# A change to a kernel

A Trainium2 kernel in raw Bass. Each change is traced through the code before it is run; then its result is given, and at the end why.

## The inputs

From the reference program:

~~~python
D_MODEL = 1024
BATCH = 1
SEQ = 2048
DEPTH = 2
N_META = 16
BLOCK = 128
ROPE_THETA = 10000.0
NORM_EPS = 1e-6
NEG_INF = -1e30
A_HEADS = 16
A_KV_HEADS = 2
A_HEAD_DIM = D_MODEL // A_HEADS
A_GROUP = A_HEADS // A_KV_HEADS
A_WINDOW = 128
A_Q_W = A_HEADS * A_HEAD_DIM
A_KV_W = A_KV_HEADS * A_HEAD_DIM
A_QKV = A_Q_W + 2 * A_KV_W
B_HEADS = 16
B_NOPE = 64
B_ROPE = 32
B_V = 64
B_Q_RANK = D_MODEL // 4
B_KV_RANK = D_MODEL // 8
B_IN = B_Q_RANK + B_KV_RANK + B_ROPE
N_GROUPS = 4
EXPERTS_PER_GROUP = 8
N_EXPERTS = N_GROUPS * EXPERTS_PER_GROUP
TOP_K = 2
D_EXPERT = D_MODEL // 4
MOE_BLOCK = 128
N_A_LAYERS = (DEPTH + 1) // 2
N_B_LAYERS = DEPTH // 2
kernel_name = "hybrid_swa_sink_mla_hier_moe_meta"
_drawn_inputs = setup_inputs
def setup_inputs(seed: int = 0) -> dict:
    key = jax.random.key(seed)
    ks = iter(jax.random.split(key, 32))
    f32 = jnp.float32
    def nrm(shape):
        return jax.random.normal(next(ks), shape, f32)
    def dense(shape, fan_in):
        return nrm(shape) * (fan_in ** -0.5)
    def gain(shape):
        return 1.0 + 0.02 * nrm(shape)
    return {
        "x": nrm((BATCH, SEQ, D_MODEL)),
        "meta_tokens": nrm((N_META, D_MODEL)),
        "attn_norm": gain((DEPTH, D_MODEL)),
        "ffn_norm": gain((DEPTH, D_MODEL)),
        "final_norm": gain((D_MODEL,)),
        "a_w_qkv": dense((N_A_LAYERS, D_MODEL, A_QKV), D_MODEL),
        "a_b_qkv": 0.02 * nrm((N_A_LAYERS, A_QKV)),
        "a_sinks": 0.5 * nrm((N_A_LAYERS, A_HEADS)),
        "a_w_o": dense((N_A_LAYERS, A_Q_W, D_MODEL), A_Q_W),
        "a_b_o": 0.02 * nrm((N_A_LAYERS, D_MODEL)),
        "b_w_in": dense((N_B_LAYERS, D_MODEL, B_IN), D_MODEL),
        "b_q_norm": gain((N_B_LAYERS, B_Q_RANK)),
        "b_kv_norm": gain((N_B_LAYERS, B_KV_RANK)),
        "b_w_uq": dense((N_B_LAYERS, B_Q_RANK, B_HEADS * (B_NOPE + B_ROPE)), B_Q_RANK),
        "b_w_ukv": dense((N_B_LAYERS, B_KV_RANK, B_HEADS * (B_NOPE + B_V)), B_KV_RANK),
        "b_w_o": dense((N_B_LAYERS, B_HEADS * B_V, D_MODEL), B_HEADS * B_V),
        "moe_w_group": dense((DEPTH, D_MODEL, N_GROUPS), D_MODEL),
        "moe_b_group": 0.01 * nrm((DEPTH, N_GROUPS)),
        "moe_w_router": dense((DEPTH, D_MODEL, N_EXPERTS), D_MODEL),
        "moe_b_router": 0.01 * nrm((DEPTH, N_EXPERTS)),
        "moe_w_gate": dense((DEPTH, N_EXPERTS, D_MODEL, D_EXPERT), D_MODEL),
        "moe_w_up": dense((DEPTH, N_EXPERTS, D_MODEL, D_EXPERT), D_MODEL),
        "moe_w_down": dense((DEPTH, N_EXPERTS, D_EXPERT, D_MODEL), D_EXPERT),
    }
def setup_inputs(seed=0):
    import zlib
    import numpy as np
    out = dict(_drawn_inputs(seed))
    spreads = {}
    factors = {'final_norm': 2.877,
     'a_sinks': 6.854,
     'b_q_norm': 5.696,
     'b_kv_norm': 6.176,
     'moe_b_group': 3.599}
    for name, (base, spread) in spreads.items():
        noise = np.random.default_rng([zlib.crc32(name.encode()), seed]).standard_normal(out[name].shape)
        drawn = base * np.exp(spread * noise) if base else spread * noise
        out[name] = __import__('jax').numpy.asarray(drawn.astype(out[name].dtype))
    for name, factor in factors.items():
        out[name] = (out[name] * factor).astype(out[name].dtype)
    return out
~~~

## The kernel

This version passes the check below. Parts that the changes do not touch are left out, as marked.

~~~python
import math
from contextlib import ExitStack
import concourse.bass as bass
import numpy as np
from concourse import mybir
F32 = mybir.dt.float32
F32R = mybir.dt.float32r
BF16 = mybir.dt.bfloat16
I32 = mybir.dt.int32
U32 = mybir.dt.uint32
ALU = mybir.AluOpType
ACT = mybir.ActivationFunctionType
# ... lines 13 to 17 left out
META = 16
NT = 1 + SEQ // P
# ... lines 20 to 22 left out
HEADS, HD = 16, 64
QW, KVW = HEADS * HD, 2 * HD
# ... lines 25 to 32 left out
GROUPS, PER, EXPERTS = 4, 8, 32
# ... lines 34 to 66 left out
def over_steps(eng, first, last, loop_from, loop_to, body, unroll=2):
    for c in range(first, loop_from):
# ... lines 69 to 75 left out
class Space:
    def __init__(self, nc, ctx, tag):
        self.nc, self.ctx, self.tag, self.taken = nc, ctx, tag, []
        ctx.callback(self.release)
    def release(self):
        self.nc.clear_and_free_semaphores(self.taken)
# ... lines 82 to 86 left out
    def sem(self, name):
        self.taken.append(self.nc.alloc_semaphore(f"{self.tag}_{name}"))
        return self.taken[-1]
# ... lines 90 to 99 left out
def attention_a(nc, io, dram):
    with ExitStack() as ctx:
# ... lines 102 to 149 left out
        consts, early = s.sem("consts"), s.sem("early")
# ... lines 151 to 186 left out
        with nc.Block() as block:
            @block.sync
            def _(sp):
                sp.dma_start(ident[:, :], io["ident"]).then_inc(early, 16)
                sp.dma_start(gcol[:, :], io["gain_a"]).then_inc(early, 16)
# ... lines 192 to 220 left out
                for k in range(4):
                    for g in range(2):
                        at = META * (2 * k + g)
                        sp.dma_start(vmeta[at:at + META, k, HD * g:HD * g + HD], v[0:META, 0, HD * g:HD * g + HD]).then_inc(vm_ready, 16)
# ... lines 225 to 280 left out
            def _(act):
# ... lines 282 to 309 left out
                def job(p, k):
# ... lines 311 to 317 left out
                act.wait_ge(early, 32)
# ... lines 319 to 324 left out
                for k in range(PAIRS):
                    job(-1, k)
                    if k == 5:
                        square(2)
                for q in range(NP + 3):
# ... lines 330 to 336 left out
                    job(n, k)
# ... lines 338 to 363 left out
            def _(dve):
# ... lines 365 to 380 left out
                def job(p, k):
# ... lines 382 to 404 left out
                dve.wait_ge(early, 32)
# ... lines 406 to 416 left out
                for k in range(2, 8, 2):
                    job(-2, k)
                for k in range(PAIRS):
                    job(-1, k)
                for q in range(NP + 4):
# ... lines 422 to 438 left out
                    job(n, k)
# ... lines 440 to 455 left out
            def _(pe):
                pe.wait_ge(early, 32)
# ... lines 458 to 500 left out
                def job(p, k):
# ... lines 502 to 517 left out
                for p in (-2, -1):
                    for k in range(PAIRS):
                        job(p, k)
                for q in range(NP + 4):
# ... lines 522 to 535 left out
                    job(n, k)
# ... lines 537 to 574 left out
def project_and_route(nc, io, dram, keep, layer):
    with ExitStack() as ctx:
        s = Space(nc, ctx, f"pr{layer}")
        first = layer == 0
# ... lines 579 to 619 left out
        both = s.sb("both", [P, 2, EXPERTS], BF16)
# ... lines 621 to 632 left out
        NCONST = 9 if first else 8
        w_in = s.sems("w_in", 4)
        w_high, w_split = s.sem("w_high"), s.sem("w_split")
        NCLEAR = 4 if first else 1
# ... lines 637 to 663 left out
        with nc.Block() as block:
            @block.sync
            def _(sp):
                sp.dma_start(o[:, 0, :], dram["oT"][0:P, :]).then_inc(o_in[0], 16)
                for c in range(DC):
                    if c >= 4:
                        sp.wait_ge(w_split, c - 3)
                    if first:
                        for g in range(2):
                            at = QW // 2 * g + HD * c
                            sp.dma_start(wo[HD * g:HD * g + HD, c % 4, :], io["a_w_o"][0, at:at + HD, :]).then_inc(w_in[c % 4], 16)
# ... lines 675 to 687 left out
                if first:
# ... lines 689 to 694 left out
                def load(i):
# ... lines 696 to 701 left out
                    if not first:
# ... lines 703 to 723 left out
            def _(pool):
# ... lines 725 to 739 left out
                def step(i):
                    if i.turn is None and i.c == 0 and first:
# ... lines 742 to 748 left out
                    if i.back(-1).live() and first:
# ... lines 750 to 761 left out
            def _(act):
# ... lines 763 to 771 left out
                for c in range(DC):
                    act.wait_ge(w_in[c % 4], 16 * (2 if first else 1) * (c // 4 + 1))
# ... lines 774 to 797 left out
            def _(dve):
# ... lines 799 to 812 left out
                def route(j):
# ... lines 814 to 848 left out
                    nc.vector.tensor_tensor(both[:, j.slot, :], hot[:, j.slot, 0, :], hot[:, j.slot, 1, :], ALU.add).then_inc(chosen, 1)
# ... lines 850 to 873 left out
                def step(i):
# ... lines 875 to 885 left out
                    if i.live():
                        for b in range(2):
                            dve.wait_ge(projected, i.count(2, 1 + b))
                            if b == 0:
                                if first:
# ... lines 891 to 909 left out
            def _(pe):
# ... lines 911 to 930 left out
                def step(i):
# ... lines 932 to 945 left out
                    if k.live():
# ... lines 947 to 949 left out
                        nc.tensor.matmul(RK[:, 0:EXPERTS], tri[:, 0:P], both[:, k.slot, :], start=True, stop=True)
                        nc.tensor.matmul(RK[:, EXPERTS:2 * EXPERTS], tri[:, P:2 * P], both[:, k.slot, :], start=True, stop=True).then_inc(ranked, 1)
# ... lines 952 to 984 left out
        U = s.ps("U", [P, 2, 512])
# ... lines 986 to 1205 left out
def combine_and_project_b(nc, io, dram, keep):
    with ExitStack() as ctx:
# ... lines 1208 to 1270 left out
        with nc.Block() as block:
# ... lines 1272 to 1475 left out
            def _(pe):
                pe.wait_ge(consts, 16 * NCONST)
                def step(i):
# ... lines 1479 to 1490 left out
                        for cc in range(DC):
                            last = nc.tensor.matmul(B[:, 2, 0:B_IN], xT[:, cc, :], win[:, cc, :], start=(cc == 0), stop=(cc == DC - 1))
                        last.then_inc(latent, 1)
                    j = i.back(1)
                    if j.live():
                        pe.wait_ge(cn_ready, j.count(1, 1))
                        pe.wait_ge(kpe_ready, j.count(1, 1))
                        if j.after(2):
                            pe.wait_ge(qT_act, j.back(2).count(2, 1))
                        for cc in range(3):
                            nc.tensor.transpose(B[:, 3, P * cc:P * cc + P], cn[:, j.slot, P * cc:P * cc + P], ident[:, :])
                        nc.tensor.transpose(B[0:ROPE, 3, 3 * P:4 * P], kpe[:, j.slot, :], ident[:, :]).then_inc(cflipped, 1)
                        pe.wait_ge(cT_ready, j.count(1, 1))
                        for b in range(2):
                            if j.after(2):
                                pe.wait_ge(qT_act if b else qT_dve, j.back(2).count(2, 2 if b else 1))
                            for cc in range(4):
                                at = P * (4 * b + cc)
                                last = nc.tensor.matmul(B[:, 4 + b, P * cc:P * cc + P], wuk[:, at:at + P], cT[:, 2, :], start=True, stop=True)
                            last.then_inc(kp, 1)
                        for b in range(2):
                            if j.after(2):
                                if b == 0:
                                    pe.wait_ge(qT_dve, j.back(2).count(2, 2))
                                else:
                                    pe.wait_ge(v_dve, j.back(1).count(1, 1))
                            elif j.after(1) and b == 1:
                                pe.wait_ge(v_dve, 1)
                            last = nc.tensor.matmul(B[:, 6 + b, :], cT[:, 2, :], wuv[:, 512 * b:512 * b + 512], start=True, stop=True)
                            last.then_inc(vp, 1)
                        for b in range(3):
                            if b == 0:
                                pe.wait_ge(x_act, i.count(1, 1) if i.live() else NT)
                            if b == 1:
                                pe.wait_ge(x_dve, i.count(1, 1) if i.live() else NT)
                            if b == 2:
                                pe.wait_ge(c_ready, i.count(1, 1) if i.live() else NT)
                            for cc in range(2):
                                last = nc.tensor.matmul(B[:, b, :], cT[:, cc, :], wuq[:, cc, 512 * b:512 * b + 512], start=(cc == 0), stop=(cc == 1))
                            last.then_inc(qp, 1)
                    k = i.back(2)
                    if k.live():
                        pe.wait_ge(roped, k.count(1, 1))
                        for a in range(4):
                            if j.live():
                                pe.wait_ge((cT_ready, k_act, k_dve, v_act)[a], j.count(1, 1))
                            else:
                                pe.wait_ge((qT_act, qT_dve)[a % 2], k.count(2, -1 + a // 2))
                            for hh in range(4):
                                n = 4 * a + hh
                                last = nc.tensor.transpose(B[0:QD, 3 + a, P * hh:P * hh + P], q[:, k.slot, QD * n:QD * n + QD], ident[:, :])
                            last.then_inc(qflipped, 1)
                over_steps(pe, 0, 2 + NT, 4, NT - 1, step, unroll=4)
def attention_b(nc, io, dram):
    PAIRS = HEADS // 2
    CK = 4
    NG = (NT - 1) // 4
    RING = 4
    def tiles_of(g):
        return range(4 * g + 1, 4 * g + 5)
    def chunks_of(t):
        pieces = [(0, META)] + [(META + P * (b - 1), P) for b in range(1, t + 1)]
        return [(pieces[c][0], sum(n for _, n in pieces[c:c + CK])) for c in range(0, t + 1, CK)]
    units = []
    for p in range(PAIRS):
        for g in range(NG):
            units += [(p, g, b) for b in [*range(1, 4 * g + 5), 0]]
        units.append((p, NG, 0))
    NU = len(units)
    PU = NU // PAIRS
    opens = {(p, g): U for U, (p, g, b) in reversed(list(enumerate(units)))}
    closes = {(p, g): U for U, (p, g, b) in enumerate(units)}
    def on_dve(U):
        p, g, b = units[U]
        return 0 < g < NG and b > 0 and (U - opens[p, g]) % 5 in (1, 3)
    scans = []
    for p in range(PAIRS):
        for g in range(NG):
            for t in ([0] if g == 0 else []) + list(tiles_of(g)):
                scans += [(p, g, h, t, c) for c in range(len(chunks_of(t))) for h in range(2)]
# ... lines 1571 to 1577 stand in the diff
            if taken == len(scans) or scans[taken][:2] != scan[:2]:
                p, g = scan[:2]
                at = work[U] if U < 0 else work[U + 1]
                at.append(("reduce", p, g))
# ... lines 1582 to 1588 stand in the diff
    index = {job: j for j, (U, job) in enumerate(jobs)}
    shifts = [job for U, job in jobs if job[0] == "shift"]
    shift_count = {job[1:]: k + 1 for k, job in enumerate(shifts)}
    def pv_count(U):
        return sum(1 for _, g, _ in units[:U + 1] if g < NG)
    pv_counts = [pv_count(U) for U in range(NU)]
    dve_adds = [sum(1 for V in range(U + 1) if on_dve(V)) for U in range(NU)]
    pool_adds = [sum(1 for V in range(U + 1) if units[V][1] < NG and not on_dve(V)) for U in range(NU)]
    with ExitStack() as ctx:
        s = Space(nc, ctx, "ab")
        ident = s.sb("ident", [P, P])
        identb = s.sb("identb", [P, P], BF16)
        mask = s.sb("mask", [P, P], BF16)
        maskT = s.sb("maskT", [P, P], BF16)
        ones = s.sb("ones", [P, HD])
        q_hi, q_lo = s.sb("q_hi", [QD + 1, 2, 2, ROWS], F32R), s.sb("q_lo", [QD, 2, 2, ROWS], F32R)
        k_hi, k_lo = s.sb("k_hi", [QD + 1, 2, 2, KEYS], F32R), s.sb("k_lo", [QD, 2, 2, KEYS], F32R)
        v = s.sb("v", [P, 2, 2, NT, HD])
        pT = s.sb("pT", [P, RING, 2, 512])
        acc = s.sb("acc", [P, 2, 2, 512])
        acc2 = s.sb("acc2", [P, 2, 2, 512])
        mx = s.sb("mx", [P, 2, NT, NG + 1])
        m = s.sb("m", [P, 2, NT])
        den = s.sb("den", [P, 512])
        o = s.sb("o", [P, 2, 512])
        o0 = s.sb("o0", [P, P])
        S = s.ps("S", [P, 2, 2, 512])
        O = s.ps("O", [P, 2, 512])
        W = s.ps("W", [P, 2, 512])
        consts = s.sem("consts")
        cleared = s.sem("cleared")
        raw_in = s.sems("raw_in", 2)
        v_in = s.sems("v_in", 2)
        high, low = s.sem("high"), s.sem("low")
        filled, emptied = s.sem("filled"), s.sem("emptied")
        m_ready = s.sem("m_ready")
        shifted = s.sem("shifted")
        scored = s.sem("scored")
        exped = s.sem("exped")
        summed = s.sem("summed")
        added_dve, added_pool = s.sem("added_dve"), s.sem("added_pool")
        merged = s.sem("merged")
        o_ready = s.sem("o_ready")
        o_out = s.sems("o_out", 2)
        o0_ready = s.sem("o0_ready")
        o0_out = s.sem("o0_out")
        def first_tile(U):
            p, g, b = units[U]
            return 0 if g == NG else max(4 * g + 1, b)
        def width(U):
            p, g, b = units[U]
            return P if g == NG else P * (4 * g + 5 - first_tile(U))
        def depth(U):
            return P if units[U][2] > 0 else META
        def raw_count(p):
            return 16 * (6 + 4 * (p // 2))
        def split_piece(p, i):
            g, kind, h = i // 4, i // 2 % 2, i % 2
            if kind == 0:
                cols = slice(P * (4 * g + 1) if g else 0, P * (4 * g + 5))
                return q_hi[0:QD, p % 2, h, cols], q_lo[0:QD, p % 2, h, cols]
            cols = slice(META + 512 * g if g else 0, META + 512 * (g + 1))
            r = QD if p < 2 else HD
            return k_hi[0:r, p % 2, h, cols], k_lo[0:r, p % 2, h, cols]
        with nc.Block() as block:
            @block.sync
            def _(sp):
                def load(p):
                    b = p % 2
                    if p >= 2:
                        sp.wait_ge(scored, PU * (p - 1))
                    for h in range(2):
                        sp.dma_start(k_lo[0:HD, b, h, :].bitcast(F32), dram["kT"][2 * p + h]).then_inc(raw_in[b], 16)
                        if p < 2:
                            sp.dma_start(k_lo[HD:QD, b, h, :].bitcast(F32), dram["kpeT"]).then_inc(raw_in[b], 16)
                        sp.dma_start(q_lo[:, b, h, :].bitcast(F32), dram["qT"][2 * p + h]).then_inc(raw_in[b], 16)
                    if p >= 2:
                        sp.wait_ge(summed, pv_counts[PU * (p - 1) - 1])
                        sp.wait_ge(filled, index["early", p - 2, NG] + 1)
                    for h in range(2):
# ... lines 1669 to 1676 left out
                for U in range(-1, NU + 8):
                    if U >= PU and U % PU == 0 and U // PU + 1 < PAIRS:
                        load(U // PU + 1)
                    for kind, p, *at in work[U]:
                        if kind == "divide":
                            g = at[0]
                            sp.wait_ge(o_ready, NG * p + g + 1)
                            sp.dma_start(oT[:, 4 * g + 1:4 * g + 5, P * p:P * p + P],
                                         o[:, g % 2, :].rearrange("r (n t) -> r n t", t=P)).then_inc(o_out[g % 2], 16)
                        if kind == "early":
                            sp.wait_ge(o0_ready, p + 1)
                            sp.dma_start(oT[:, 0, P * p:P * p + P], o0[:, :]).then_inc(o0_out, 16)
                for b in range(2):
                    sp.wait_ge(o_out[b], 16 * PAIRS * NG // 2)
                sp.wait_ge(o0_out, 16 * PAIRS)
            @block.gpsimd
            def _(pool):
# ... lines 1694 to 1705 left out
                def add(U):
                    p, g, b = units[U]
                    G, n, r = (NG * p + g) % 2, width(U), depth(U)
                    pool.wait_ge(exped, U + 1)
                    to = acc[0:r, G, :, 512 - n:512]
                    if U == opens[p, g]:
                        if NG * p + g >= 2:
                            before = (p, g - 2) if g >= 2 else (p - 1, g + 2)
                            pool.wait_ge(filled, index[("divide", *before)] + 1)
# ... lines 1715 to 1727 left out
                for U in range(NU):
                    p, u = divmod(U, PU)
                    if units[U][1] < NG and not on_dve(U):
                        add(U)
                    if p == 0 and u in (0, 1, 2, 3, 5, 6, 7, 8, 14, 15, 16, 17):
                        lower(0, 4 + (0, 1, 2, 3, 5, 6, 7, 8, 14, 15, 16, 17).index(u))
# ... lines 1734 to 1736 left out
            def _(act):
# ... lines 1738 to 1743 left out
                for U in range(NU):
# ... lines 1745 to 1747 left out
                    if U >= RING:
                        V = U - RING
                        if units[V][1] == NG:
                            act.wait_ge(filled, index["early", units[V][0], NG] + 1)
# ... lines 1752 to 1762 left out
            def _(dve):
                dve.wait_ge(cleared, 1)
                def scan(j, p, g, h, t, c):
                    n = chunks_of(t)[c][1]
                    dve.wait_ge(filled, j + 1)
                    nc.vector.reduce_max(mx[:, h, t, c:c + 1], W[:, j % 2, 0:n], AX.X).then_inc(emptied, 1)
# ... lines 1769 to 1774 left out
                def shift(j, p, g, h):
                    dve.wait_ge(filled, j + 1)
                    if g == NG:
                        for k in range(2):
                            last = nc.vector.tensor_scalar(q_hi[QD:QD + 1, p % 2, k, 0:P], W[QD:QD + 1, j % 2, P * k:P * k + P], -1.0, None, ALU.mult)
                            if k == 0:
                                last.then_inc(shifted, 1)
                    else:
                        last = nc.vector.tensor_scalar(q_hi[QD:QD + 1, p % 2, h, P * (4 * g + 1):P * (4 * g + 5)], W[QD:QD + 1, j % 2, :], -1.0, None,
                                                       ALU.mult)
                        last.then_inc(shifted, 1)
                    dve.drain().then_inc(emptied, 1)
                def divide(j, p, g):
                    G = NG * p + g
                    dve.wait_ge(filled, j + 1)
                    dve.wait_ge(summed, pv_counts[closes[p, g]])
                    if G >= 2:
                        dve.wait_ge(o_out[g % 2], 16 * (G // 2))
                    nc.vector.reciprocal(den[:, :], W[:, j % 2, :]).then_inc(emptied, 1)
                    dve.drain()
                    nc.vector.tensor_tensor(o[:, g % 2, :], O[:, g % 2, :], den[:, :], ALU.mult).then_inc(o_ready, 1)
                def early(j, p):
                    dve.wait_ge(filled, j + 1)
                    if p >= 1:
                        dve.wait_ge(o0_out, 16 * p)
                    nc.vector.reciprocal(den[:, 0:P], W[:, j % 2, P:2 * P])
                    dve.drain()
                    nc.vector.tensor_tensor(o0[:, :], W[:, j % 2, 0:P], den[:, 0:P], ALU.mult).then_inc(o0_ready, 1)
                    dve.drain().then_inc(emptied, 1)
                def add(U):
                    p, g, b = units[U]
                    G, n = (NG * p + g) % 2, width(U)
                    dve.wait_ge(exped, U + 1)
                    to = acc2[:, G, :, 512 - n:512]
                    if U == opens[p, g] + 1:
                        if NG * p + g >= 2:
                            dve.wait_ge(merged, NG * p + g - 1)
# ... lines 1812 to 1815 left out
                for U in range(-1, NU + 8):
                    for job in work[U]:
                        kind, *at = job
                        if kind == "scan":
                            scan(index[job], *at)
                        if kind == "reduce":
                            reduce(*at)
                        if kind == "shift":
                            shift(index[job], *at)
                        if kind == "divide":
                            divide(index[job], *at)
                        if kind == "early":
                            early(index[job], at[0])
                    if 1 <= U <= NU and on_dve(U - 1):
                        add(U - 1)
            @block.tensor
            def _(pe):
                pe.wait_ge(consts, 16 * 4)
                pe.wait_ge(cleared, 1)
                def score(U):
                    p, g, b = units[U]
                    n, at = width(U), P * first_tile(U)
                    kb = slice(META + P * (b - 1), META + P * b) if b else slice(0, P)
                    if U == opens[p, g]:
                        pe.wait_ge(low, 16 * p + 4 * (g % NG + 1))
                        pe.wait_ge(shifted, shift_count[p, g, 0 if g == NG else 1])
                    if U >= 2:
                        pe.wait_ge(exped, U - 1)
                    diagonal = g == NG or b >= 4 * g + 1
                    for h in range(2):
                        to, qs = S[:, U % 2, h, 0:n], slice(at, at + n)
                        nc.tensor.matmul(to, k_hi[:, p % 2, h, kb], q_hi[:, p % 2, h, qs], start=True, stop=False)
                        nc.tensor.matmul(to, k_hi[0:QD, p % 2, h, kb], q_lo[:, p % 2, h, qs], start=False, stop=False)
                        last = nc.tensor.matmul(to, k_lo[:, p % 2, h, kb], q_hi[0:QD, p % 2, h, qs], start=False, stop=not diagonal)
                        if diagonal:
                            last = nc.tensor.matmul(S[:, U % 2, h, 0:P], identb[:, :], maskT[:, :], start=False, stop=True)
                    last.then_inc(scored, 1)
                def room(j):
                    if j >= 2:
                        pe.wait_ge(emptied, j - 1)
                def scan(j, p, g, h, t, c):
                    lo, n = chunks_of(t)[c]
                    pe.wait_ge(high, 16 * p + 4 * (g + 1))
                    room(j)
                    diagonal = c == len(chunks_of(t)) - 1
                    last = nc.tensor.matmul(W[:, j % 2, 0:n], q_hi[0:QD, p % 2, h, P * t:P * t + P], k_hi[0:QD, p % 2, h, lo:lo + n],
                                            start=True, stop=not diagonal)
                    if diagonal:
                        d = min(P, n)
                        last = nc.tensor.matmul(W[:, j % 2, n - d:n], identb[:, :], mask[:, 0:d], start=False, stop=True)
                    last.then_inc(filled, 1)
                def shift(j, p, g, h):
                    pe.wait_ge(m_ready, NG * p + g % NG + 1)
                    room(j)
                    for k in range(2 if g == NG else 4):
                        one = m[:, k, 0:1] if g == NG else m[:, h, 4 * g + 1 + k:4 * g + 2 + k]
                        last = nc.tensor.transpose(W[:, j % 2, P * k:P * k + P], one.to_broadcast([P, P]), ident[:, :])
                    last.then_inc(filled, 1)
                def divide(j, p, g):
                    G = NG * p + g
                    pe.wait_ge(merged, G + 1)
                    room(j)
                    for h in range(2):
                        last = nc.tensor.matmul(W[HD * h:HD * h + HD, j % 2, :], ones[:, :], acc[:, G % 2, h, :], start=True, stop=True)
                    last.then_inc(filled, 1)
                def early(j, p):
                    U = closes[p, NG]
                    pe.wait_ge(exped, U + 1)
                    pe.wait_ge(v_in[p % 2], 32 * (p // 2 + 1))
                    room(j)
                    for h in range(2):
                        weights = pT[0:META, U % RING, h, 0:P]
                        nc.tensor.matmul(W[HD * h:HD * h + HD, j % 2, 0:P], v[0:META, p % 2, h, 0, :], weights, start=True, stop=True)
                        last = nc.tensor.matmul(W[HD * h:HD * h + HD, j % 2, P:2 * P], ones[0:META, :], weights, start=True, stop=True)
                    last.then_inc(filled, 1)
                def attend(U):
                    p, g, b = units[U]
                    n, r, G = width(U), depth(U), NG * p + g
                    pe.wait_ge(exped, U + 1)
                    if U == opens[p, g]:
                        pe.wait_ge(v_in[p % 2], 32 * (p // 2 + 1))
                        if G >= 2:
                            pe.wait_ge(o_ready, G - 1)
                    for h in range(2):
# ... lines 1900 to 1920 stand in the diff
        return nc.values_load(counts[0:1, at], min_val=0, max_val=2 * KEYS)
    with nc.If(count(slice(EXPERTS, EXPERTS + 1)) > 0):
        with nc.Fori(0, EXPERTS) as e:
            n = count(bass.ds(e, 1))
            with nc.If(n > CAP):
                with nc.Fori(0, OVER) as b:
                    with nc.If(n > b * P + CAP):
                        expert_block(nc, io, dram, layer, e, e * STRIDE + b * P + CAP)
def expert_block(nc, io, dram, layer, e, start):
    with ExitStack() as ctx:
        s = Space(nc, ctx, f"eb{layer}")
        ident = s.sb("ident", [P, P])
        wg = s.sb("wg", [P, DC, FE])
        wu = s.sb("wu", [P, DC, FE])
        wd = s.sb("wd", [P, FC, D])
        slot = s.sb("slot", [P, 2], I32)
        x = s.sb("x", [P, D])
        xT = s.sb("xT", [P, DC, P])
        act_g = s.sb("act_g", [P, FC, P])
        hT = s.sb("hT", [P, FC, P])
        y = s.sb("y", [P, D])
        T = s.ps("T", [P, 2, 512])
        G = s.ps("G", [P, 512])
        U = s.ps("U", [P, 512])
        Y = s.ps("Y", [P, 2, 512])
        ident_in, slot_in, gu_in, d_in, x_in = (s.sem(n) for n in ("ident_in", "slot_in", "gu_in", "d_in", "x_in"))
        flipped, copied, gated, silued, h_ready, downed, y_ready, y_out = (
            s.sem(n) for n in ("flipped", "copied", "gated", "silued", "h_ready", "downed", "y_ready", "y_out"))
        def of_expert(t):
            return t[bass.ds(e, 1)].rearrange("a p n -> (a p) n")
        with nc.Block() as block:
            @block.sync
            def _(sp):
                sp.dma_start(slot[:, :], dram["slot"][bass.ds(start, P), :]).then_inc(slot_in, 16)
                sp.dma_start(ident[:, :], io["ident"]).then_inc(ident_in, 16)
                for w, name in ((wg, "moe_w_gate"), (wu, "moe_w_up")):
                    sp.dma_start(w[:, :, :].rearrange("p c f -> p (c f)"),
                                 of_expert(io[name][layer].rearrange("e (p c) f -> e p (c f)", c=DC))).then_inc(gu_in, 16)
                sp.dma_start(wd[:, :, :].rearrange("p c f -> p (c f)"),
                             of_expert(io["moe_w_down"][layer].rearrange("e (p c) f -> e p (c f)", c=FC))).then_inc(d_in, 16)
            @block.gpsimd
            def _(pool):
                pool.wait_ge(slot_in, 16)
                pool.indirect_dma_start(x[:, :], None, dram["xn"], bass.IndirectOffsetOnAxis(ap=slot[:, 0:1], axis=0)).then_inc(x_in, 16)
                pool.wait_ge(y_ready, 2)
                pool.indirect_dma_start(dram["y"], bass.IndirectOffsetOnAxis(ap=slot[:, 1:2], axis=0), y[:, :], None,
                                        bounds_check=2 * ROWS - 1, oob_is_err=False).then_inc(y_out, 16)
                pool.wait_ge(y_out, 16)
            @block.scalar
            def _(act):
                for b in range(2):
                    act.wait_ge(flipped, b + 1)
                    nc.scalar.copy(xT[:, 4 * b:4 * b + 4, :].rearrange("p c t -> p (c t)"), T[:, b, :]).then_inc(copied, 1)
                act.wait_ge(gated, 1)
                nc.scalar.activation(act_g[:, :, :].rearrange("p c t -> p (c t)"), G[:, 0:FC * P], ACT.Silu).then_inc(silued, 1)
                act.wait_ge(downed, 1)
                nc.scalar.copy(y[:, 0:512], Y[:, 0, :]).then_inc(y_ready, 1)
            @block.vector
            def _(dve):
                dve.wait_ge(silued, 1)
                nc.vector.tensor_tensor(hT[:, :, :].rearrange("p c t -> p (c t)"), act_g[:, :, :].rearrange("p c t -> p (c t)"),
                                        U[:, 0:FC * P], ALU.mult).then_inc(h_ready, 1)
                dve.wait_ge(downed, 2)
                nc.vector.tensor_copy(y[:, 512:D], Y[:, 1, :]).then_inc(y_ready, 1)
            @block.tensor
            def _(pe):
                pe.wait_ge(ident_in, 16)
                pe.wait_ge(x_in, 16)
                for b in range(2):
                    for c in range(4 * b, 4 * b + 4):
                        last = nc.tensor.transpose(T[:, b, P * (c % 4):P * (c % 4) + P],
                                                   x[:, :].rearrange("p (q c) -> p c q", c=DC)[:, c, :], ident[:, :])
                    last.then_inc(flipped, 1)
                pe.wait_ge(gu_in, 32)
                pe.wait_ge(copied, 2)
                for w, out in ((wg, G), (wu, U)):
                    for k in range(FC):
                        for c in range(DC):
                            last = nc.tensor.matmul(out[:, P * k:P * k + P], w[:, c, :].rearrange("p (q k) -> p k q", k=FC)[:, k, :], xT[:, c, :],
                                                    start=(c == 0), stop=(c == DC - 1))
# ... lines 2001 to 2092 left out
def program(nc, io, out):
    dram = {}
    def scratch(name, shape, dt=F32):
        dram[name] = nc.dram_tensor(f"scratch_{name}", shape, dt, kind="Internal").ap()
# ... lines 2097 to 2157 left out
def kernel(**inputs):
# ... lines 2159 to 2166 left out
    io = {k[3:]: nc.dram_tensor(k, a.shape, mybir.dt.from_np(a.dtype), kind="ExternalInput").ap() for k, a in arrays.items()}
    out = nc.dram_tensor("out", (1, SEQ, D), F32, kind="ExternalOutput").ap()
# ... lines 2169 to 2171 left out
~~~

## The check

Each version is built for the chip and then run in the instruction-level simulator with its race detector on. The run must end, and the outputs must be finite and agree with the reference within bounds. A version can fail by a data race, a semaphore race, a deadlock, NaN or inf, wrong values, a read of memory that it has not written, or a refusal by the build. The simulator fills memory that was never written with NaN and refuses most reads of bytes that still belong to an earlier tile. The race detector takes semaphore waits and drains, with what follows from them, as order. Queue order serves between TensorE's matmuls and transposes, except in the row-tile case below; on another engine it does not order a compute instruction's write after an earlier compute instruction's read, whatever the distance. It also counts as data races, when nothing orders them, two engines on one PSUM bank and 32-partition quadrant, reads included; two matmuls from different row tiles of one tiling mode into one bank and quadrant; and two Pool instructions in which different Q7 cores both read or both write the same 16 partitions, the cores being counted from each operand's start partition. A wait on an engine's compute instruction covers its earlier compute instructions. Most reads of SBUF or PSUM bytes last written under another tensor's name are refused, padding included.

## Change 1, to the kernel above

~~~diff
--- before.py
+++ after.py
@@ -1571,7 +1571,7 @@
     work = {U: [] for U in range(-1, NU + 8)}
     taken = 0
     for U in range(-1, NU):
-        while taken < len(scans) and taken < (12 if U < 0 else min(2 * U + 44, 4 * U + 18)):
+        while taken < len(scans) and taken < (12 if U < 0 else min(2 * U + 46, 4 * U + 26)):
             scan = scans[taken]
             work[U].append(("scan", *scan))
             taken += 1
@@ -1582,7 +1582,7 @@
                 if g == 0:
                     at.append(("shift", p, NG, 0))
                 at += [("shift", p, g, h) for h in range(2)]
-                assert U < 0 or U + 1 < opens[p, g]
+                assert U < 0 or (U + 1) // 2 < opens[p, g] // 2
     for (p, g), U in closes.items():
         work[U + 2 if g == NG else U + 4].append(("early" if g == NG else "divide", p, g))
     jobs = [(U, job) for U in range(-1, NU + 8) for job in work[U] if job[0] != "reduce"]
@@ -1900,21 +1900,25 @@
                         last = nc.tensor.matmul(O[HD * h:HD * h + HD, G % 2, 512 - n:512], v[0:r, p % 2, h, b, :], pT[0:r, U % RING, h, 0:n],
                                                 start=(U == opens[p, g]), stop=(U == closes[p, g]), skip_group_check=True)
                     last.then_inc(summed, 1)
-                for U in range(-1, NU + 8):
-                    if 0 <= U < NU:
-                        score(U)
-                    for job in work[U]:
-                        kind, *at = job
-                        if kind == "scan":
-                            scan(index[job], *at)
-                        if kind == "shift":
-                            shift(index[job], *at)
-                        if kind == "divide":
-                            divide(index[job], *at)
-                        if kind == "early":
-                            early(index[job], at[0])
-                    if 0 <= U - 2 < NU and units[U - 2][1] < NG:
-                        attend(U - 2)
+                for first in range(-2, NU + 8, 2):
+                    both = (first, first + 1)
+                    for U in both:
+                        if 0 <= U < NU:
+                            score(U)
+                    for U in both:
+                        for job in work.get(U, []):
+                            kind, *at = job
+                            if kind == "scan":
+                                scan(index[job], *at)
+                            if kind == "shift":
+                                shift(index[job], *at)
+                            if kind == "divide":
+                                divide(index[job], *at)
+                            if kind == "early":
+                                early(index[job], at[0])
+                    for U in both:
+                        if 0 <= U - 2 < NU and units[U - 2][1] < NG:
+                            attend(U - 2)
 def experts_beyond(nc, io, dram, keep, layer):
     counts = keep["counts"]
     def count(at):
~~~

### Trace

1. The hunks.
 - Hunk 1 raises the scan look-ahead bound from `min(2 * U + 44, 4 * U + 18)` to `min(2 * U + 46, 4 * U + 26)`. It moves scan, reduce and shift jobs among the `work` lists (W banks, `filled`, `emptied`, `m_ready`, `shifted`).
 - Hunk 2 loosens the assert to `(U + 1) // 2 < opens[p, g] // 2`.
 - Hunk 3 makes TensorE walk units in pairs: both scores, then both job lists, then `attend(first - 2)` and `attend(first - 1)`. It touches S, W, O, pT and the waits on `exped`, `low`, `shifted`, `emptied`, `o_ready`.

2. Sizes. NT = 17 and NG = 4. The groups have 5, 9, 13 and 17 units plus one for g = NG, so PU = 45 and NU = 360. For p = 0, `opens` is 0, 5, 14, 27, 44 and `closes` is 4, 13, 26, 43, 44. The chunk counts give 12, 18, 26 and 34 scans per group, cumulatively 12, 30, 56, 90 per pair.

3. Does the new assert hold, and do shifts precede their scores?
 - p = 0: g1 reaches 30 at U = 1 (4+26), so its shift is in work[2]; 1 < 5//2 = 2. g2 reaches 56 at U = 8 (58), shift in work[9]; 4 < 7. g3 reaches 90 at U = 22, shift in work[23]; 11 < 13.
 - General p ≥ 1, where the 2U term rules: g0 ends at 45p-17, g1 at 45p-8, g2 at 45p+5, g3 at 45p+22. The shifts sit at 45p-16, -7, +6, +23 against opens 45p, +5, +14, +27. The gaps are at least 4, so the halves differ for either parity.
 - The g = NG shift goes out with g = 0, far before its unit 45p+44. The assert tests exactly what the pair walk needs, since scores of a pair precede its jobs.

4. Job order. `jobs` and `index` run in rising U, and within a pair TensorE takes work[first] before work[first+1]. VectorE also walks rising U. W slot `j % 2` and the counts `filled >= j + 1` and `emptied >= j - 1` therefore agree on both engines. The first pair is (-2, -1): `work.get(-2, [])` is empty and work[-1] is taken. The last pair is (366, 367), and 367 = NU + 7. Nothing is dropped or doubled.

5. Can the second score of a pair block? `score(first + 1)` waits `exped >= first`, the exp of unit first-1. ScalarE needs `scored` for it, issued in the previous pair, and the pT slot of unit first-5. Attend(first-5) was issued by the pair starting at first-4 at the latest, whose attends are first-6 and first-5. Where unit first-5 is a g = NG unit, its early job is in work[first-3], also in an earlier pair. At U = 5 the pair is (4, 5): `exped >= 4` needs unit 3, scored in pair (2, 3). This closes at `pe.wait_ge(exped, U - 1)`. S slot U % 2 is still guarded by the same wait.

6. VectorE in between. Before work[first+1], VectorE runs `add(first - 1)`, needing `exped >= first`, already scored in the earlier pair. `add(first)` comes after work[first+1], and its exp depends on a score issued before those jobs. So `room(j)` always gets its drain. Does the wait `merged, NG * p + g - 1` bite? It is for group G-2; for g = 2 that closes at 4 against an add at 15. Closed.

7. GpSimd. `low` for p = 0 g1 comes from `lower` after u = 3, whose add waits `exped >= 4`, met by scores of pair (2, 3). Score(5) follows in pair (4, 5). For g2 the lowers are at u = 5..8 before 14, and for g3 at 14..17 before 27. A GpSimd merge can wait on VectorE adds: group 2 has `on_dve` unit 25 (offset 11), added after work[26]. TensorE scores 26 and 27 first. Score(27) needs `exped >= 26`, `low` 16 and the shift in work[23], none of them behind that merge. Group 3's last such unit is 40, added after work[41], before pair (44, 45) scores the next pair's opening at 45. No cycle in the printed lines. The unprinted lowers for p ≥ 1 cannot be placed.

8. Attends. `attend(first - 1)` waits `exped >= first`, whose score lies in the previous pair. At the opening unit it waits `o_ready >= G - 1`: group (p,3) closes at 45p+43, divides at 45p+47, and (p+1,1) attends unit 45p+50. The divide's own wait on `summed` at `closes` is for an attend in a pair before the divide's: close 4 is attended in pair (6, 7), divide in (8, 9); close 13 in pair (14, 15), divide at 17 in (16, 17). O keeps its two banks in order.

9. acc reuse: the GpSimd add at the opening of G waits `filled` of the divide of G-2. For g = 2 the divide is at 8 against 14; for (p+1, 1) it is at 45p+47 against 45p+50. With pairs, p = 0: divide 47 in pair (46, 47), and score 50 in (50, 51). p = 1: divide 92 in (92, 93), and score 95 in (94, 95). Both are earlier.

10. Early jobs: unit 44 is exped, its early job is in work[46], and its exp needs score 44 and the pT slot of unit 40. ScalarE waits for that fill before unit 48, scored in pair (48, 49). pT slot 0 is safe.

11. Buffers under the deeper look-ahead. The first scan of pair p moves to U = 45p-22 (from 45p-21). It reads `q_hi` and `k_hi` of slot p % 2 under `high >= 16 * p + 4`. The load for p is issued at 45(p-1), after `scored >= 45(p-1)`, so 23 units earlier. The shift rows of `q_hi` for p are written at 45p-16, after p-2's last score at 45(p-1)-1, ordered by TensorE's `filled`. `mx` and `m` of the next pair's group 0 are rewritten long after the shifts that read them; the reduce for (p,3) is first in work[45p+23]. Closed by VectorE's job order, `m_ready`, and the wait on `filled` and the drain in each shift.

12. Is `high` early enough? For p = 0, group 2 scans now begin at U = 2 (old 4) and group 3 at U = 8 (old 10). Scores 3 and 9 are issued before those jobs, so ScalarE can get through exp(3) and exp(9) first, only one unit short of the old reach. For later pairs the shift is at most one unit. The lines that raise `high` are left out, so a late placement there would deadlock; nothing printed shows one.

13. PSUM and races. No new tensor or operand appears. TensorE's reordered matmuls are matched to readers by the same counts on S, W and O, which are separate banks. The PSUM page of the Trainium skill makes bank × quadrant the unit to guard, and those guards are unchanged. Accumulation groups in O stay in unit order; S and W groups start and finish within one call.

14. Weighing. Every printed wait resolves, and the loosened assert matches the pair walk. The riskiest point is the opening score, moved ahead of its pair's jobs and closed by `assert U < 0 or (U + 1) // 2 < opens[p, g] // 2`. The remaining doubt is a deadlock through the unseen `high` or `low` schedule. A pass is forecast.

Verdict before the run: it passes the check (chance of passing: 83 in 100).

### Result

The version passed the check. It also gave the right result on a Trainium2 chip.

## Why change 1 passed

A near version deadlocked:

~~~text
DeadlockException: Deadlock detected!
simulate(): machine quiescent with 7 timeline(s) still parked — deadlock:
  Core 0: DVE waits for PE, PE waits for DVE.
  The program has branches, so an instruction said to be still to come may never run.
  Core 0: DVE is stuck at I-16858 (TensorScalarPtr, kernel.py:1783): ab_filled (Sem109) is 33 and must be >= 34. PE I-19303 (Matmult, kernel.py:1872) would add 1, but comes 11 instructions after I-19291, where PE is stuck; 798 more instructions would add to it.
[cut]
~~~

From that version to this one:

~~~diff
--- before.py
+++ after.py
@@ -1572,5 +1572,5 @@
     taken = 0
     for U in range(-1, NU):
-        while taken < len(scans) and taken < (12 if U < 0 else min(2 * U + 44, 4 * U + 18)):
+        while taken < len(scans) and taken < (12 if U < 0 else min(2 * U + 46, 4 * U + 26)):
             scan = scans[taken]
             work[U].append(("scan", *scan))
@@ -1583,5 +1583,5 @@
                     at.append(("shift", p, NG, 0))
                 at += [("shift", p, g, h) for h in range(2)]
-                assert U < 0 or U + 1 < opens[p, g]
+                assert U < 0 or (U + 1) // 2 < opens[p, g] // 2
     for (p, g), U in closes.items():
         work[U + 2 if g == NG else U + 4].append(("early" if g == NG else "divide", p, g))
~~~

TensorE now issues both scores of a pair before either job list, so a shift must be filled in an earlier pair than the score that waits for it. The tightest case is p = 0, g = 1, opening at unit 5. `min(2 * U + 46, 4 * U + 26)` reaches scan 30 at U = 1. Its shifts land in `work[2]`, pair (2, 3), ahead of `score(5)` in pair (4, 5).

The near version kept `4 * U + 18`, which reaches 30 only at U = 3, so the shifts fell in `work[4]`. `score(5)` was issued first, at `pe.wait_ge(shifted, ...)`. The message agrees: `work[-1]` holds 12 scans and 3 shifts, and 18 more scans make 33 jobs, so the g = 1 shift has j = 33 and needs `ab_filled` 34, which stood at 33. DVE waited for that fill at its TensorScalarPtr, while PE, stuck at I-19291, waited for DVE; that PE's wait is the one on `shifted` is read from the code.

The old assert, `U + 1 < opens[p, g]`, accepted 4 < 5. The new one would refuse 2 < 2. The rule comes from the code: in-order issue on TensorE plus the counts, confirmed by the message.

The trace in hindsight. The forecast was right, and step 3 decided it: 1 < 2, 4 < 7 and 11 < 13 for pair 0, then gaps of 16, 12, 8 and 4 units, all recount.

Steps 1 and 14 are false in one word. Step 1 says hunk 2 "loosens the assert" and step 14 calls it "the loosened assert". The new test is stricter: it implies `U + 1 < opens[p, g]`, and it rejects U + 1 = 4 against 5, which the old one accepts.

Steps 7 and 12 left open the unprinted schedule behind `low` for p ≥ 1 and behind `high`; the clean run settles both as no deadlock. The trace named no second fault.

To carry over. When an engine's loop is regrouped so that several waiting steps are issued before the jobs that feed them, recompute for each wait which group holds its producer, starting with the smallest gap and an odd opening index. Check that any guarding assert compares groups rather than single steps.
